# A change to a kernel

A Trainium2 kernel in Tile. Each change is traced through the code before it is run; then its result is given, and at the end why.

## The inputs

From the reference program:

~~~python
D_MODEL = 1024
BATCH = 1
SEQ = 256
DEPTH = 2
HEAD_DIM = 64
ROT_DIM = HEAD_DIM // 4
ROPE_THETA = 500000.0
DIFF_HEADS = 4
DIFF_VDIM = 2 * HEAD_DIM
SB_HEADS = 8
MOBA_HEADS = 8
MOBA_BLOCK = 256
MOBA_TOPK = 3
MOBA_Q_CHUNK = 64
Q_BLOCK = 128
FFN_DIM = 2816
NORM_EPS = 1e-6
DIFF_QK_W = DIFF_HEADS * 2 * HEAD_DIM
DIFF_W = DIFF_HEADS * DIFF_VDIM
SB_W = SB_HEADS * HEAD_DIM
MOBA_W = MOBA_HEADS * HEAD_DIM
IN_SIZES = (DIFF_QK_W, DIFF_QK_W, DIFF_W, SB_W, SB_W, SB_W, MOBA_W, MOBA_W, MOBA_W, D_MODEL, D_MODEL, D_MODEL)
IN_W = 3 * (DIFF_QK_W + DIFF_QK_W // 2) + 3 * SB_W + 3 * MOBA_W - 3 * (DIFF_QK_W // 2) + 3 * D_MODEL - 3 * DIFF_QK_W + DIFF_QK_W * 2 + DIFF_W
kernel_name = "hybrid_diff_stickbreak_moba_macaron"
_drawn_inputs = setup_inputs
def setup_inputs(seed: int = 0) -> dict:
    key = jax.random.key(seed)
    ks = jax.random.split(key, 24)
    f32 = jnp.float32
    def nrm(k, shape, fan_in):
        return jax.random.normal(k, shape, f32) * (fan_in ** -0.5)
    def gain(k, shape):
        return 1.0 + 0.02 * jax.random.normal(k, shape, f32)
    L, D = DEPTH, D_MODEL
    return {
        "x": jax.random.normal(ks[0], (BATCH, SEQ, D), f32),
        "w_in": nrm(ks[1], (L, D, IN_W), D),
        "w_diff_o": nrm(ks[2], (L, DIFF_W, D), DIFF_W),
        "w_sb_o": nrm(ks[3], (L, SB_W, D), SB_W),
        "w_moba_o": nrm(ks[4], (L, MOBA_W, D), MOBA_W),
        "w_out": nrm(ks[5], (L, D, D), D),
        "lam_q1": 0.1 * jax.random.normal(ks[6], (L, HEAD_DIM), f32),
        "lam_k1": 0.1 * jax.random.normal(ks[7], (L, HEAD_DIM), f32),
        "lam_q2": 0.1 * jax.random.normal(ks[8], (L, HEAD_DIM), f32),
        "lam_k2": 0.1 * jax.random.normal(ks[9], (L, HEAD_DIM), f32),
        "diff_norm_g": gain(ks[10], (L, DIFF_VDIM)),
        "ffn1_wg": nrm(ks[11], (L, D, FFN_DIM), D),
        "ffn1_wu": nrm(ks[12], (L, D, FFN_DIM), D),
        "ffn1_wd": nrm(ks[13], (L, FFN_DIM, D), FFN_DIM),
        "ffn2_wg": nrm(ks[14], (L, D, FFN_DIM), D),
        "ffn2_wu": nrm(ks[15], (L, D, FFN_DIM), D),
        "ffn2_wd": nrm(ks[16], (L, FFN_DIM, D), FFN_DIM),
        "g_ffn1_pre": gain(ks[17], (L, D)),
        "g_ffn1_post": gain(ks[18], (L, D)),
        "g_mix_pre": gain(ks[19], (L, D)),
        "g_mix_post": gain(ks[20], (L, D)),
        "g_ffn2_pre": gain(ks[21], (L, D)),
        "g_ffn2_post": gain(ks[22], (L, D)),
    }
def setup_inputs(seed=0):
    import zlib
    import numpy as np
    out = dict(_drawn_inputs(seed))
    spreads = {}
    factors = {'lam_q2': 3.227,
     'diff_norm_g': 3.524,
     'g_ffn1_post': 3.798,
     'g_mix_post': 2.82,
     'g_ffn2_pre': 4.358,
     'g_ffn2_post': 18.982}
    for name, (base, spread) in spreads.items():
        noise = np.random.default_rng([zlib.crc32(name.encode()), seed]).standard_normal(out[name].shape)
        drawn = base * np.exp(spread * noise) if base else spread * noise
        out[name] = __import__('jax').numpy.asarray(drawn.astype(out[name].dtype))
    for name, factor in factors.items():
        out[name] = (out[name] * factor).astype(out[name].dtype)
    return out
~~~

## The kernel

This version passes the check below.

~~~python
import math
from contextlib import ExitStack
import concourse.bass as bass
import concourse.tile as tile
from concourse import mybir
from concourse._compat import with_exitstack
F32 = mybir.dt.float32
F32R = mybir.dt.float32r
BF16 = mybir.dt.bfloat16
AF = mybir.ActivationFunctionType
ALU = mybir.AluOpType
AX = mybir.AxisListType
PSUM = bass.MemoryType.PSUM
P = 128
D = 1024
KD = D // P
SEQ = 256
NT = SEQ // P
L = 2
FF = 2816
FC = 256
NFC = FF // FC
HEADS = 8
HD = 64
ROT = 16
EPS = 1e-6
BIG = 1.0e30
BLK = 2048
FFN_BLKS = 3 * NFC
IN_CHUNKS = 15
MIX_BLKS = 2 * IN_CHUNKS + 6 + 4
LAYER_BLKS = 2 * FFN_BLKS + MIX_BLKS
LAG = 4
AHEAD = 2
W_BUFS = 6
RAW_BUFS = 2
SPLIT = 1024
RAMP = 4
TICK = 2
C_ID, C_MS, C_MZ, C_TRI, C_ONE, C_ROPE = 0, 128, 256, 384, 512, 640
C_W = C_ROPE + NT * 2 * ROT
class Stream:
    def __init__(self, nc, wall, raw, wp):
        self.nc, self.wall, self.raw, self.wp = nc, wall, raw, wp
        self.raws, self.ready = {}, {}
        self.n = 0
    def load(self, i):
        nc = self.nc
        if i not in self.raws:
            w = self.raws[i] = self.raw.tile([P, BLK], F32, tag="raw", name=f"raw{i}")
            step = BLK // 2 if i == 0 else BLK
            for c in range(0, BLK, step):
                nc.sync.dma_start(w[:, c:c + step], self.wall[i, :, c:c + step])
        return self.raws[i]
    def upto(self, j):
        nc = self.nc
        while self.n < min(j, L * LAYER_BLKS):
            i = self.n
            w = self.load(i)
            hi = self.wp.tile([P, BLK], F32R, tag="whi", name=f"whi{i}")
            lo = self.wp.tile([P, BLK], F32R, tag="wlo", name=f"wlo{i}")
            for c in range(0, BLK, SPLIT):
                c = slice(c, c + SPLIT)
                nc.scalar.activation(hi[:, c], w[:, c], AF.Copy)
                nc.vector.tensor_sub(lo[:, c], w[:, c], hi[:, c].bitcast(F32))
            self.ready[i] = (hi, lo)
            self.n += 1
    def get(self, j):
        self.upto(j + 1)
        return self.ready[j]
@with_exitstack
def trunk(ctx: ExitStack, tc, x, wall, gpre, gpost, lamv, dgain, cst, out):
    nc = tc.nc
    cp = ctx.enter_context(tc.tile_pool(name="const", bufs=1))
    raw = ctx.enter_context(tc.tile_pool(name="raw", bufs=RAW_BUFS))
    wp = ctx.enter_context(tc.tile_pool(name="w", bufs=W_BUFS))
    sp = ctx.enter_context(tc.tile_pool(name="act", bufs=2))
    ps = ctx.enter_context(tc.tile_pool(name="ps", bufs=2, space=PSUM))
    warm = cp.tile([P, 1], F32, tag="warm", name="warm")
    nc.gpsimd.memset(warm, 0.0)
    nc.scalar.activation(warm, warm, AF.Silu)
    xs = [cp.tile([P, D], F32, tag=f"x{t}", name=f"x{t}") for t in range(NT)]
    for h in (0, D // 2):
        nc.sync.dma_start(xs[0][:, h:h + D // 2], x[:P, h:h + D // 2])
    ident = cp.tile([P, P], F32, tag="ident", name="ident")
    nc.scalar.dma_start(ident, cst[:, C_ID:C_ID + P])
    gains = {}
    def gain(kind, i):
        if (kind, i) not in gains:
            src = gpre if kind == "pre" else gpost
            g = sp.tile([P, D], F32, tag="gain", name=f"g{kind}{i}", bufs=2)
            nc.sync.dma_start(g, bass.AP(tensor=src.tensor, offset=src.offset + i * D,
                                         ap=[[0, P], [1, D]]))
            gains[kind, i] = g
        return gains[kind, i]
    gain("pre", 0)
    w = Stream(nc, wall, raw, wp)
    w.load(0)
    nc.sync.dma_start(xs[1], x[P:, :])
    w.load(1)
    cs = sp.tile([P, C_W], F32, tag="mg", name="cs", bufs=2)
    nc.sync.dma_start(cs, cst)
    lv = sp.tile([P, L, 4, HD], F32, tag="mg", name="lv", bufs=2)
    nc.sync.dma_start(lv, bass.AP(tensor=lamv.tensor, offset=lamv.offset,
                                  ap=[[0, P], [1, L * 4 * HD]]))
    dg = cp.tile([P, L], F32, tag="dg", name="dg")
    nc.sync.dma_start(dg, dgain)
    nhalf = cp.tile([P, 4], F32, tag="nhalf", name="nhalf")
    nc.gpsimd.memset(nhalf, -0.5)
    def rstd_of(ssq, n, k, scale, name, tag="rstd"):
        r = sp.tile([P, k], F32, tag=tag, name=name, bufs=4)
        nc.gpsimd.tensor_scalar(r, ssq, scale ** -2 / n, EPS * scale ** -2, op0=ALU.mult, op1=ALU.add)
        nc.gpsimd.tensor_tensor(r, r, nhalf[:, :k], op=ALU.pow)
        return r
    def sumsq(src, n, name):
        junk = sp.tile([P, n], F32, tag="t4", name=name + "j", bufs=4)
        s = sp.tile([P, 1], F32, tag="ssq", name=name + "s", bufs=4)
        nc.scalar.activation(junk, src, AF.Square, accum_out=s)
        return s
    side, waiting = [], []
    def tick():
        for task in waiting:
            if next(task, side) is side:
                side.remove(task)
        waiting.clear()
    def start(task):
        next(task)
        side.append(task)
        return task
    def finish(task):
        for _ in task:
            pass
    def pair(nk, name, tag, bufs):
        return [sp.tile([P, nk, P], F32R, tag=tag + c, name=name + c, bufs=bufs) for c in "hl"]
    def split_T(src, dst, a, n, name):
        hi, lo = (d[:, a:a + n] for d in dst)
        pt = ps.tile([P, 4, P], F32, tag="tr", name=name)
        for k in range(n):
            nc.tensor.transpose(pt[:, k, :], src[:, (a + k) * P:(a + k + 1) * P], ident)
        nc.scalar.activation(hi, pt[:, :n], AF.Copy)
        nc.vector.tensor_sub(lo, pt[:, :n], hi.bitcast(F32))
    def split_T_later(src, dst, a, n, name):
        yield
        split_T(src, dst, a, n, name)
    def prenorm(t, i, name):
        xg = sp.tile([P, D], F32, tag="t4", name=name + "g", bufs=4)
        nc.vector.tensor_mul(xg, xs[t], gain("pre", i))
        r = rstd_of(sumsq(xs[t], D, name), D, 1, 1.0, name + "r", "rpre")
        yield
        xT = pair(KD, name + "T", "xT", NT)
        for a in (0, 4):
            split_T(xg, xT, a, 4, f"{name}p{a}")
        yield
        return xT, r
    def postnorm(t, acc, i, scale, name):
        ssq = sumsq(acc, D, name)
        r = rstd_of(ssq, D, 1, scale, name + "r")
        y = sp.tile([P, D], F32, tag="t4", name=name + "y", bufs=4)
        nc.vector.scalar_tensor_tensor(y, acc, r, gain("post", i), op0=ALU.mult, op1=ALU.mult)
        nc.vector.tensor_add(xs[t], xs[t], y)
    def mm3(o, xT, k, wblk, kk, width, first, last):
        xh, xl = xT
        wh, wl = (b.rearrange("p (k n) -> p k n", n=width) for b in wblk)
        banks = range(0, width, 512)
        for n in banks:
            nc.tensor.matmul(o[:, n:n + 512], xh[:, k, :], wh[:, kk, n:n + 512],
                             start=first, stop=False)
            nc.tensor.matmul(o[:, n:n + 512], xh[:, k, :], wl[:, kk, n:n + 512],
                             start=False, stop=False)
        for n in banks:
            nc.tensor.matmul(o[:, n:n + 512], xl[:, k, :], wh[:, kk, n:n + 512],
                             start=False, stop=last)
    def proj(o, xT, j, nhb):
        for hb in range(nhb):
            wb = w.get(j + hb)
            for kk in range(4):
                mm3(o, xT, 4 * hb + kk, wb, kk, 512, hb == 0 and kk == 0,
                    hb == nhb - 1 and kk == 3)
                if kk == TICK:
                    tick()
            if hb < nhb - 1:
                yield
    def wide(acc, xT, k0, j, first, last):
        wb = w.get(j)
        for kk in range(2):
            mm3(acc, xT, k0 + kk, wb, kk, D, first and kk == 0, last and kk == 1)
            if kk == TICK // 2:
                tick()
    def ffn(t, l, which, j):
        nm = f"f{l}{which}{t}"
        xT, r = yield from prenorm(t, 3 * l + (0 if which == 0 else 2), nm)
        acc = ps.tile([P, D], F32, tag="acc", name=nm + "acc")
        hs = {}
        def down(c):
            wide(acc, hs.pop(c), 0, jd[c], c == 0, c == NFC - 1)
        ju, jd, n = {}, {}, j
        for c in range(NFC):
            ju[c] = n
            n += 2
            if c:
                jd[c - 1] = n
                n += 1
        jd[NFC - 1] = n
        for c in range(NFC):
            gu = ps.tile([P, 512], F32, tag="gu", name=f"{nm}gu{c}")
            yield from proj(gu, xT, ju[c], 2)
            s = sp.tile([P, FC], F32, tag="tok", name=f"{nm}s{c}", bufs=4)
            nc.scalar.activation(s, gu[:, :FC], AF.Silu, scale=r)
            h = sp.tile([P, FC], F32, tag="tok", name=f"{nm}h{c}", bufs=4)
            nc.vector.scalar_tensor_tensor(h, gu[:, FC:], r, s, op0=ALU.mult, op1=ALU.mult)
            hs[c] = pair(FC // P, f"{nm}hT{c}", "mT", 4)
            start(split_T_later(h, hs[c], 0, FC // P, f"{nm}hp{c}"))
            yield
            if c:
                down(c - 1)
                yield
        down(NFC - 1)
        postnorm(t, acc, 3 * l + (0 if which == 0 else 2), 0.5, nm + "o")
    rope_t = cp.tile([P, NT * 2 * ROT], F32, tag="rope", name="rope_t")
    rope = rope_t.rearrange("p (t k r) -> p t k r", t=NT, k=2)
    ident_b = cp.tile([P, P], BF16, tag="identb", name="ident_b")
    mask_s = cp.tile([P, P], BF16, tag="masks", name="mask_s")
    mask_z = cp.tile([P, P], BF16, tag="maskz", name="mask_z")
    tri = cp.tile([P, 2, P], F32R, tag="tri", name="tri")
    lam = cp.tile([P, L], F32, tag="lam", name="lam")
    lsum = cp.tile([P, L, 2], F32, tag="lsum", name="lsum")
    def constants():
        nc.vector.tensor_copy(rope_t, cs[:, C_ROPE:C_W])
        nc.vector.tensor_copy(ident_b, ident)
        for m, c in ((mask_s, C_MS), (mask_z, C_MZ)):
            nc.vector.tensor_copy(m, cs[:, c:c + P])
        nc.vector.tensor_copy(tri, cs[:, C_TRI:C_TRI + 2 * P].rearrange("p (a b) -> p a b", a=2))
        lprod = sp.tile([P, L, 2, HD], F32, tag="tok", name="lprod", bufs=4)
        nc.vector.tensor_mul(lprod, lv[:, :, 0:4:2, :], lv[:, :, 1:4:2, :])
        nc.vector.tensor_reduce(lsum, lprod, axis=AX.X, op=ALU.add)
        nc.scalar.activation(lsum, lsum, AF.Exp)
        linit = [0.8 - 0.6 * math.exp(-0.3 * l) for l in range(L)]
        for l in range(L):
            nc.vector.scalar_tensor_tensor(lam[:, l:l + 1], lsum[:, l, 0:1], linit[l], lsum[:, l, 1:2],
                                           op0=ALU.add, op1=ALU.subtract)
            nc.vector.tensor_scalar(dg[:, l:l + 1], dg[:, l:l + 1], 1.0 - linit[l], None, op0=ALU.mult)
    kT, vS = {}, {}
    def rotate(src, t, name):
        s = src.rearrange("p (h d) -> p h d", d=HD)
        cc = rope[:, t, 0, None, :].to_broadcast([P, HEADS, ROT])
        sn = rope[:, t, 1, :]
        h = ROT // 2
        a = sp.tile([P, HEADS, ROT], F32, tag="rot", name=name + "ra", bufs=4)
        b = sp.tile([P, HEADS, ROT], F32, tag="rot", name=name + "rb", bufs=4)
        nc.vector.tensor_mul(a, s[:, :, :ROT], cc)
        nc.vector.tensor_mul(b[:, :, :h], s[:, :, h:ROT], sn[:, None, :h].to_broadcast([P, HEADS, h]))
        nc.vector.tensor_mul(b[:, :, h:], s[:, :, :h], sn[:, None, h:].to_broadcast([P, HEADS, h]))
        nc.vector.tensor_add(s[:, :, :ROT], a, b)
    def heads_T(dst, o, t, scale, rot, name, tag, bufs):
        tok = sp.tile([P, 512], F32, tag="tok", name=name + "tok", bufs=4)
        nc.scalar.activation(tok, o, AF.Copy, scale=scale)
        if rot:
            rotate(tok, t, name)
        r = sp.tile([P, 4, P], F32, tag=tag, name=name, bufs=bufs)
        dst.append(r)
        yield
        pt = ps.tile([P, 4, P], F32, tag="tr", name=name + "p")
        for k in range(4):
            nc.tensor.transpose(pt[:, k, :], tok[:, k * P:(k + 1) * P], ident)
        nc.scalar.activation(r, pt, AF.Copy)
    def head(a, h):
        return a[(h % 2) * HD:(h % 2 + 1) * HD, h // 2, :]
    def groups(t):
        per = 8 // (t + 1)
        return [range(g * per, (g + 1) * per) for g in range(t + 1)]
    def softmax(t, mixer, qT, ms, name):
        nk, n = (t + 1) * P, len(ms) // 2
        s = ps.tile([P, 2, n, nk], F32, tag="acc", name=name + "S")
        for b in range(2):
            nc.tensor.matmul(s[:, b, :, t * P:], ident_b, mask_s[:, None, :].to_broadcast([P, n, P]),
                             start=True, stop=False, skip_group_check=True)
        for i, m in enumerate(ms):
            for kb in range(t + 1):
                nc.tensor.matmul(s[:, i % 2, i // 2, kb * P:(kb + 1) * P], head(qT, m),
                                 head(kT[mixer, kb], m),
                                 start=False, stop=True, skip_group_check=True)
        mn = sp.tile([P, 2, n], F32, tag="mn", name=name + "m")
        nc.vector.tensor_reduce(mn, s, axis=AX.X, op=ALU.min)
        e = sp.tile([P, 2, n, nk], F32, tag="t4", name=name + "e", bufs=4)
        sm = sp.tile([P, 2, n], F32, tag="sm", name=name + "s")
        for i in range(2 * n):
            b, i = i % 2, i // 2
            nc.scalar.activation(e[:, b, i, :], s[:, b, i, :], AF.Exp, bias=mn[:, b, i:i + 1],
                                 scale=-1.0, accum_out=sm[:, b, i:i + 1])
        r = sp.tile([P, 2, n], F32, tag="rs", name=name + "r")
        nc.vector.reciprocal(r, sm)
        return e, r
    def maps_T(e, cols, t, name):
        pt = ps.tile([P, 4, P], F32, tag="tr", name=name + "p")
        blocks = [(a, kb) for a in cols for kb in range(t + 1)]
        for n, (a, kb) in enumerate(blocks):
            nc.tensor.transpose(pt[:, n, :], e[:, a % 2, a // 2, kb * P:(kb + 1) * P], ident)
        r = sp.tile([P, 4, P], F32, tag="tok", name=name, bufs=4)
        nc.scalar.activation(r[:, :len(blocks)], pt[:, :len(blocks)], AF.Copy)
        return {b: r[:, n, :] for n, b in enumerate(blocks)}
    def diff_attention(y, t, l, qT, name):
        yield
        po = sp.tile([P, 4, P], F32, tag="tok", name=name + "o", bufs=4)
        for g, ms in enumerate(groups(t)):
            e, r = softmax(t, "a", qT, ms, f"{name}g{g}")
            yield
            n = len(ms) // 2
            lr = sp.tile([P, n], F32, tag="lr", name=f"{name}lr{g}")
            nc.vector.tensor_scalar(lr, r[:, 1, :], lam[:, l:l + 1], None, op0=ALU.mult)
            for i in range(n):
                nc.vector.tensor_scalar(e[:, 1, i, :], e[:, 1, i, :], lr[:, i:i + 1], None,
                                        op0=ALU.mult)
                nc.vector.scalar_tensor_tensor(e[:, 0, i, :], e[:, 0, i, :], r[:, 0, i:i + 1],
                                               e[:, 1, i, :], op0=ALU.mult, op1=ALU.subtract)
            yield
            wT = maps_T(e, range(0, 2 * n, 2), t, f"{name}T{g}")
            yield
            pa = ps.tile([P, n, P], F32, tag="tr", name=f"{name}a{g}")
            for i in range(n):
                h = ms[0] // 2 + i
                for kb in range(t + 1):
                    nc.tensor.matmul(pa[:, i, :], wT[2 * i, kb], vS["a", kb][:, h * P:(h + 1) * P],
                                     start=kb == 0, stop=kb == t, skip_group_check=True)
            nc.scalar.activation(po[:, ms[0] // 2:ms[0] // 2 + n, :], pa, AF.Copy)
            yield
        sq = sp.tile([P, 4, P], F32, tag="tok", name=name + "sq", bufs=4)
        nc.scalar.activation(sq, po, AF.Square)
        ssq = sp.tile([P, 4], F32, tag="ssq4", name=name + "ssq")
        nc.vector.tensor_reduce(ssq, sq, axis=AX.X, op=ALU.add)
        rs = rstd_of(ssq, P, 4, 1.0, name + "rs")
        nc.vector.tensor_mul(po, po, rs[:, :, None].to_broadcast([P, 4, P]))
        yield
        pt = ps.tile([P, 4, P], F32, tag="tr", name=name + "at")
        for h in range(4):
            nc.tensor.transpose(pt[:, h, :], po[:, h, :], ident)
        nc.scalar.activation(y[0], pt, AF.Copy, scale=dg[:, l:l + 1])
        nc.vector.scalar_tensor_tensor(y[1], pt, dg[:, l:l + 1], y[0].bitcast(F32), op0=ALU.mult,
                                       op1=ALU.subtract)
    def moba_attention(y, t, qT, name):
        yield
        for g, ms in enumerate(groups(t)):
            e, r = softmax(t, "c", qT, ms, f"{name}g{g}")
            yield
            n = len(ms)
            for i in range(n):
                eh = e[:, i % 2, i // 2, :]
                nc.vector.tensor_scalar(eh, eh, r[:, i % 2, i // 2:i // 2 + 1], None, op0=ALU.mult)
            yield
            pa = ps.tile([P, n // 2, P], F32, tag="gu", name=f"{name}a{g}")
            per = 4 // (t + 1)
            for c in range(n // per):
                cols = range(c * per, (c + 1) * per)
                pT = maps_T(e, cols, t, f"{name}T{g}{c}")
                yield
                for i in cols:
                    for kb in range(t + 1):
                        nc.tensor.matmul(head(pa, i), vS["c", kb][:, ms[i] * HD:(ms[i] + 1) * HD],
                                         pT[i, kb], start=kb == 0, stop=kb == t, skip_group_check=True)
            put(pa, y, ms)
    def put(pa, y, ms):
        c = slice(ms[0] // 2, ms[0] // 2 + len(ms) // 2)
        nc.scalar.activation(y[0][:, c, :], pa, AF.Copy)
        nc.vector.tensor_sub(y[1][:, c, :], pa, y[0][:, c, :].bitcast(F32))
    def stick_attention(y, t, qT, name):
        yield
        for g, ms in enumerate(groups(t)):
            nm = f"{name}g{g}"
            n = len(ms) // 2
            blocks = range(t + 1)
            z = ps.tile([P, 2, t + 1, n, P], F32, tag="acc", name=nm + "z")
            for b in range(2):
                nc.tensor.matmul(z[:, b, t], ident_b,
                                 mask_z[:, None, :].to_broadcast([P, n, P]), start=True, stop=False,
                                 skip_group_check=True)
            for kb in blocks:
                for i, h in enumerate(ms):
                    nc.tensor.matmul(z[:, i % 2, kb, i // 2, :], head(kT["b", kb], h), head(qT, h),
                                     start=False, stop=True, skip_group_check=True)
            a = sp.tile([P, 2, t + 1, n, P], F32, tag="t4", name=nm + "a", bufs=4)
            nc.scalar.activation(a, z, AF.Abs)
            nc.scalar.activation(a, a, AF.Exp, scale=-1.0)
            nc.scalar.activation(a, a, AF.Ln, bias=1.0)
            nc.vector.scalar_tensor_tensor(a, z, 0.0, a, op0=ALU.max, op1=ALU.add)
            sh = sp.tile([P, 2, t + 1, n, P], F32R, tag="t4", name=nm + "sh", bufs=4)
            sl = sp.tile([P, 2, t + 1, n, P], F32R, tag="t4", name=nm + "sl", bufs=4)
            nc.scalar.activation(sh, a, AF.Copy)
            nc.vector.tensor_sub(sl, a, sh.bitcast(F32))
            yield
            yield
            for b in range(2):
                for kb in blocks:
                    for k2 in range(kb, t + 1):
                        for s in (sh, sl):
                            nc.tensor.matmul(z[:, b, kb], tri[:, 0 if k2 == kb else 1, :],
                                             s[:, b, k2], start=False, stop=True,
                                             skip_group_check=True)
            wt = sp.tile([P, 2, t + 1, n, P], F32, tag="t4", name=nm + "w", bufs=4)
            nc.scalar.activation(wt, z, AF.Exp)
            yield
            pa = ps.tile([P, n, P], F32, tag="tr", name=nm + "o")
            for i, h in enumerate(ms):
                for kb in blocks:
                    nc.tensor.matmul(head(pa, i), vS["b", kb][:, h * HD:(h + 1) * HD],
                                     wt[:, i % 2, kb, i // 2, :],
                                     start=kb == 0, stop=kb == t, skip_group_check=True)
            put(pa, y, ms)
            yield
    def mixer(t, l, j):
        nm = f"m{l}{t}"
        xT, r = yield from prenorm(t, 3 * l + 1, nm)
        rq = sp.tile([P, 2], F32, tag="rq", name=nm + "rq", bufs=2)
        for i in range(2):
            nc.gpsimd.tensor_scalar(rq[:, i:i + 1], r, 0.25 * i - 0.125, None, op0=ALU.mult)
        ys, att = {}, {}
        mT = pair(KD, nm + "gT", "gT", 1)
        mg = sp.tile([P, D], F32, tag="mg", name=nm + "mg", bufs=2)
        def gated(mx, j):
            for n in range(2):
                o = ps.tile([P, 512], F32, tag="gu", name=f"{nm}{mx}g{n}")
                yield from proj(o, xT, j, 2)
                s = sp.tile([P, 512], F32, tag="tok", name=f"{nm}{mx}s{n}", bufs=4)
                nc.scalar.activation(s, o, AF.Sigmoid, scale=r)
                yield
                o = ps.tile([P, 512], F32, tag="gu", name=f"{nm}{mx}y{n}")
                finish(att[mx])
                yield from proj(o, ys[mx], j + 2, 1)
                j += 3
                m = mg[:, n * 512:(n + 1) * 512]
                if mx == "a":
                    nc.vector.tensor_mul(m, s, o)
                else:
                    nc.vector.tensor_mul(s, s, o)
                    nc.vector.tensor_add(m, m, s)
                if mx == "c":
                    start(split_T_later(mg, mT, 4 * n, 4, f"{nm}gp{n}"))
                yield
        for mx in "abc":
            qk = []
            for part in range(3):
                o = ps.tile([P, 512], F32, tag="gu", name=f"{nm}{mx}{part}")
                yield from proj(o, xT, j, 2)
                j += 2
                n = f"{nm}{mx}{'qkv'[part]}"
                rot = mx != "b"
                if part == 0:
                    start(heads_T(qk, o, t, rq[:, :1] if rot else rq[:, 1:], rot, n, "qT", 5))
                elif part == 1:
                    start(heads_T(qk, o, t, r, rot, n, "qT", 5))
                    kT[mx, t] = qk[1]
                else:
                    v = sp.tile([P, 512], F32, tag="v", name=n, bufs=3)
                    nc.scalar.activation(v, o, AF.Copy, scale=r)
                    vS[mx, t] = v
                if part < 2:
                    yield
            n = f"{nm}{mx}"
            y = ys[mx] = pair(4, n + "y", "mT", 4)
            if mx == "a":
                att[mx] = start(diff_attention(y, t, l, qk[0], n))
                yield
            elif mx == "b":
                att[mx] = start(stick_attention(y, t, qk[0], n))
                yield
                yield from gated("a", j)
                j += 6
            else:
                att[mx] = start(moba_attention(y, t, qk[0], n))
                yield
                yield from gated("b", j)
                yield from gated("c", j + 6)
                j += 12
        acc = ps.tile([P, D], F32, tag="acc", name=nm + "acc")
        for q in range(4):
            wide(acc, mT, 2 * q, j + q, q == 0, q == 3)
            if q < 3:
                yield
        postnorm(t, acc, 3 * l + 1, 1.0, nm + "o")
    def tokens(t):
        for l in range(L):
            j = l * LAYER_BLKS
            yield from ffn(t, l, 0, j)
            yield from mixer(t, l, j + FFN_BLKS)
            yield from ffn(t, l, 1, j + FFN_BLKS + MIX_BLKS)
        nc.scalar.dma_start(out[t * P:(t + 1) * P, :], xs[t])
    lanes = [tokens(t) for t in range(NT)]
    done = [0] * NT
    def go(t, block=True):
        waiting[:] = side if block else []
        if block:
            done[t] += 1
            w.upto(max(done) + AHEAD)
        next(lanes[t], None)
    next(lanes[0])
    go(0, False)
    next(lanes[1])
    for n, size in enumerate(L * [FFN_BLKS, MIX_BLKS, FFN_BLKS]):
        order = []
        for i in range(size):
            lag = LAG if n else min(LAG, 1 + i // RAMP)
            order += [(i + lag - 0.5, 1), (i, 0)]
        order += [(size + LAG - 2, -1)]
        if True:
            order += [((LAG if n else 1) - 1.5 + 0.9, -2)]
        for _, t in sorted(order):
            if n == 0 and t == 0 and done[0] == FFN_BLKS // 2:
                constants()
            if t >= 0:
                go(t)
            else:
                go(-1 - t, False)
def _blocks(a):
    import numpy as np
    def f(n):
        return np.asarray(a[n])
    layers = []
    for l in range(L):
        def ffn(n):
            wg = f(n + "_wg")[l].reshape(KD, P, NFC, FC)
            wu = f(n + "_wu")[l].reshape(KD, P, NFC, FC)
            gu = np.stack([wg, wu], axis=3)
            gu = gu.transpose(2, 0, 1, 3, 4).reshape(NFC, 2, 4, P, 512)
            gu = gu.transpose(0, 1, 3, 2, 4).reshape(NFC, 2, P, BLK)
            wd = f(n + "_wd")[l].reshape(NFC, 2, P, D).transpose(0, 2, 1, 3).reshape(NFC, P, BLK)
            order = []
            for c in range(NFC):
                order += [gu[c, 0], gu[c, 1]]
                if c:
                    order.append(wd[c - 1])
            return order + [wd[NFC - 1]]
        win = f("w_in")[l].reshape(2, 4, P, IN_CHUNKS, 512).transpose(3, 0, 2, 1, 4)
        win = win.reshape(IN_CHUNKS, 2, P, BLK)
        def chunks(c):
            return [win[c + i, h] for i in range(3) for h in range(2)]
        def gated(i, n):
            wo = f(n)[l].reshape(4, P, 2, 512).transpose(2, 1, 0, 3).reshape(2, P, BLK)
            return [b for h in range(2) for b in (win[9 + 2 * i + h, 0], win[9 + 2 * i + h, 1], wo[h])]
        mix = chunks(0) + chunks(3) + gated(0, "w_diff_o") + chunks(6)
        mix += gated(1, "w_sb_o") + gated(2, "w_moba_o")
        wout = f("w_out")[l].reshape(4, 2, P, D).transpose(0, 2, 1, 3).reshape(4, P, BLK)
        mix += list(wout)
        layers += ffn("ffn1") + mix + ffn("ffn2")
    return np.stack(layers)
def _constants():
    import numpy as np
    i = np.arange(P)
    c = np.zeros((P, C_W), np.float32)
    c[:, C_ID:C_ID + P] = np.eye(P)
    c[:, C_MS:C_MS + P] = np.where(i[None, :] > i[:, None], BIG, 0.0)
    c[:, C_MZ:C_MZ + P] = np.where(i[:, None] >= i[None, :], -BIG, 0.0)
    c[:, C_TRI:C_TRI + P] = np.where(i[:, None] >= i[None, :], -1.0, 0.0)
    c[:, C_ONE:C_ONE + P] = -1.0
    pos = np.arange(SEQ, dtype=np.float32)
    inv = np.float32(500000.0) ** (-np.arange(0, ROT, 2, dtype=np.float32) / np.float32(ROT))
    ang = pos[:, None] * inv[None, :].astype(np.float32)
    cos, sin = np.cos(ang), np.sin(ang)
    table = np.stack([np.concatenate([cos, cos], 1), np.concatenate([-sin, sin], 1)], axis=1)
    c[:, C_ROPE:] = table.reshape(NT, P, 2 * ROT).transpose(1, 0, 2).reshape(P, -1)
    return c
def kernel(**inputs):
    import numpy as np
    import concourse.bacc as bacc
    from concourse.bass_utils import run_bass_kernel_spmd
    a = {k: np.asarray(v) for k, v in inputs.items()}
    arrays = {
        "x": a["x"].reshape(SEQ, D),
        "wall": _blocks(a),
        "gpre": np.stack([a["g_ffn1_pre"], a["g_mix_pre"], a["g_ffn2_pre"]], 1).reshape(3 * L, D),
        "gpost": np.stack([a["g_ffn1_post"], a["g_mix_post"], a["g_ffn2_post"]], 1).reshape(3 * L, D),
        "lamv": np.stack([a["lam_q1"], a["lam_k1"], a["lam_q2"], a["lam_k2"]], 1),
        "dgain": a["diff_norm_g"].T,
        "cst": _constants(),
    }
    arrays = {k + "_dram": np.ascontiguousarray(v) for k, v in arrays.items()}
    nc = bacc.Bacc("TRN2", target_bir_lowering=False, num_devices=1,
                   dynamic_dma_scratch_size=1024)
    args = [nc.dram_tensor(k, v.shape, F32, kind="ExternalInput").ap() for k, v in arrays.items()]
    o = nc.dram_tensor("out_dram", (SEQ, D), F32, kind="ExternalOutput").ap()
    with tile.TileContext(nc) as tc:
        trunk(tc, *args, o)
    r = run_bass_kernel_spmd(nc, [arrays], core_ids=[0])
    return r.results[0]["out_dram"].reshape(1, SEQ, D)
~~~

## The check

Each version is built for the chip and then run in the instruction-level simulator with its race detector on. The run must end, and the outputs must be finite and agree with the reference within bounds. A version can fail by a data race, a semaphore race, a deadlock, NaN or inf, wrong values, a read of memory that it has not written, or a refusal by the build. The simulator fills memory that was never written with NaN and refuses most reads of bytes that still belong to an earlier tile. Tile gives a tile its slot at its first write; tiles of one tag take their slots in the order in which the code first writes them, while other ready work may be reordered; a deadlock over slots is found when the kernel is built.

## Change 1, to the kernel above

~~~diff
--- before.py
+++ after.py
@@ -30,47 +30,54 @@
 IN_CHUNKS = 15
 MIX_BLKS = 2 * IN_CHUNKS + 6 + 4
 LAYER_BLKS = 2 * FFN_BLKS + MIX_BLKS
-LAG = 4
-AHEAD = 2
+LAG = 3
 W_BUFS = 6
 RAW_BUFS = 2
-SPLIT = 1024
+HALF = BLK // 2
 RAMP = 4
-TICK = 2
+TICK = 3
+LEAD = 4
+MORE = 1
 C_ID, C_MS, C_MZ, C_TRI, C_ONE, C_ROPE = 0, 128, 256, 384, 512, 640
 C_W = C_ROPE + NT * 2 * ROT
 class Stream:
     def __init__(self, nc, wall, raw, wp):
         self.nc, self.wall, self.raw, self.wp = nc, wall, raw, wp
         self.raws, self.ready = {}, {}
-        self.n = 0
-    def load(self, i):
+        self.n = self.loaded = 0
+    def load(self, j):
+        while self.loaded < min(j, L * LAYER_BLKS):
+            i = self.loaded
+            w = self.raws[i] = self.raw.tile([P, BLK], F32, tag="raw", name=f"raw{i}")
+            step = HALF if i == 0 else BLK
+            for c in range(0, BLK, step):
+                self.nc.sync.dma_start(w[:, c:c + step], self.wall[i, :, c:c + step])
+            self.loaded += 1
+    def split(self, n=1):
         nc = self.nc
-        if i not in self.raws:
-            w = self.raws[i] = self.raw.tile([P, BLK], F32, tag="raw", name=f"raw{i}")
-            step = BLK // 2 if i == 0 else BLK
-            for c in range(0, BLK, step):
-                nc.sync.dma_start(w[:, c:c + step], self.wall[i, :, c:c + step])
-        return self.raws[i]
-    def upto(self, j):
-        nc = self.nc
-        while self.n < min(j, L * LAYER_BLKS):
-            i = self.n
-            w = self.load(i)
-            hi = self.wp.tile([P, BLK], F32R, tag="whi", name=f"whi{i}")
-            lo = self.wp.tile([P, BLK], F32R, tag="wlo", name=f"wlo{i}")
-            for c in range(0, BLK, SPLIT):
-                c = slice(c, c + SPLIT)
-                nc.scalar.activation(hi[:, c], w[:, c], AF.Copy)
-                nc.vector.tensor_sub(lo[:, c], w[:, c], hi[:, c].bitcast(F32))
-            self.ready[i] = (hi, lo)
+        for _ in range(n):
+            i, h = divmod(self.n, 2)
+            if i == L * LAYER_BLKS:
+                return
+            self.load(i + 1)
+            if h == 0:
+                self.ready[i] = [self.wp.tile([P, BLK], F32R, tag="w" + c, name=f"w{c}{i}")
+                                 for c in ("hi", "lo")]
+            c = slice(h * HALF, (h + 1) * HALF)
+            hi, lo = (a[:, c] for a in self.ready[i])
+            w = self.raws[i][:, c]
+            nc.scalar.activation(hi, w, AF.Copy)
+            nc.vector.tensor_sub(lo, w, hi.bitcast(F32))
             self.n += 1
+            if h:
+                self.load(i + 1 + RAW_BUFS)
     def get(self, j):
-        self.upto(j + 1)
+        self.split(max(0, 2 * (j + 1) - self.n))
         return self.ready[j]
 @with_exitstack
 def trunk(ctx: ExitStack, tc, x, wall, gpre, gpost, lamv, dgain, cst, out):
     nc = tc.nc
+    ctx.enter_context(tc.manual_schedule())
     cp = ctx.enter_context(tc.tile_pool(name="const", bufs=1))
     raw = ctx.enter_context(tc.tile_pool(name="raw", bufs=RAW_BUFS))
     wp = ctx.enter_context(tc.tile_pool(name="w", bufs=W_BUFS))
@@ -95,9 +102,9 @@
         return gains[kind, i]
     gain("pre", 0)
     w = Stream(nc, wall, raw, wp)
-    w.load(0)
+    w.load(1)
     nc.sync.dma_start(xs[1], x[P:, :])
-    w.load(1)
+    w.load(2)
     cs = sp.tile([P, C_W], F32, tag="mg", name="cs", bufs=2)
     nc.sync.dma_start(cs, cst)
     lv = sp.tile([P, L, 4, HD], F32, tag="mg", name="lv", bufs=2)
@@ -145,8 +152,8 @@
     def prenorm(t, i, name):
         xg = sp.tile([P, D], F32, tag="t4", name=name + "g", bufs=4)
         nc.vector.tensor_mul(xg, xs[t], gain("pre", i))
+        yield
         r = rstd_of(sumsq(xs[t], D, name), D, 1, 1.0, name + "r", "rpre")
-        yield
         xT = pair(KD, name + "T", "xT", NT)
         for a in (0, 4):
             split_T(xg, xT, a, 4, f"{name}p{a}")
@@ -488,7 +495,8 @@
         waiting[:] = side if block else []
         if block:
             done[t] += 1
-            w.upto(max(done) + AHEAD)
+            lead = w.n - 2 * max(done)
+            w.split(2 if lead < LEAD and MORE else 1)
         next(lanes[t], None)
     next(lanes[0])
     go(0, False)
~~~

### Trace

**Step 1. Hunks in order.**
- Constants: `LAG` 4→3, `TICK` 2→3; `AHEAD` and `SPLIT` go; `HALF`=1024, `LEAD`=4 and `MORE`=1 arrive.
- `Stream`: loads and splits are counted apart. `split` works in half blocks, on tags `raw` (2 slots), `whi` and `wlo` (6 each).
- `trunk`: `tc.manual_schedule()` is entered, so the printed order is meant as the issue order.
- Start: `w.load(1)`, `w.load(2)` replace `w.load(0)`, `w.load(1)`.
- `prenorm`: the first `yield` moves ahead of `rstd_of(sumsq(...))`.
- `go`: `w.upto` becomes `w.split(2 if lead < LEAD and MORE else 1)`.

**Step 2. Raw slots.** `load(j)` is exclusive of j, so `load(1)` and `load(2)` fill raw0 and raw1. After half 1 of block i, `self.load(i + 1 + RAW_BUFS)` reaches raw i+2, which takes raw i's slot. Both reads of raw i are already printed by then. Every half is written by DMA before its read. At the end, `min(j, L * LAYER_BLKS)` and `if i == L * LAYER_BLKS: return` bound the indices.

**Step 3. Names and operands in `split`.** `hi` and `lo` are F32R slices of 1024 columns in SBUF. ScalarE writes `hi`; VectorE reads `hi.bitcast(F32)` and writes `lo`. The tags `"w" + c` give `whi` and `wlo`. `get(j)` returns a two-element list, which `wh, wl = (... for b in wblk)` unpacks. The operands are of the same kind as before.

**Step 4. Weight slots: can block i+6 be written before lane 1 reads block i?**
- First trips: done0=1 gives lead −2, n=2; lane 1 item 0 has lead 0, n=4; lane 0 item 1 n=6; lane 1 n=8; item 2 n=10, then 11; item 3 n=13, then 14; item 4 n=15; item 5 n=17; lane 1 item 4 n=18.
- Steady: lane 0 sees lead 4 and adds 1, lane 1 sees 5 and adds 1, so n = 2·done0+6.
- Lane 1 consumes item i when done0=i+3. Then n=2i+12, so blocks up to i+5 are whole. The first half of block i+6 is written in lane 0's next `go`, after that read.
- Phase tail: lane 1's last three items take the lead to 6, 7, 8. Block size+3 starts in item size−2's `go`; its slot held size−3, which is already read.
- Next phase: leads 6, 5, 4 start block size+4 at item 0 (size−2 read) and block size+5 at item 2 (size−1 read).

Six slots suffice exactly.

**Step 5. `prenorm`.** `xg` stays live over the first yield as before. `junk` and `r` are now written after it, before any use of `r`. `xs[t]` does not change between, because after its load only the same lane's `postnorm` writes it. Lane 0 holds `xg` over lane 1's items size−3 and size−2; in the mixer those are `wide` blocks, which take no `t4`. Lane 1 holds it over lane 0's items 0 to 2, which take none either.

**Step 6. `TICK`.** In `proj`, `kk` runs over 0..3, so `kk == 3` is met once, now after the last `mm3` of the call. In `wide`, `TICK // 2` is 1, as before. Every blocking `go` thus ticks once, for the tasks of both lanes.

**Step 7. Do two `gu` slots suffice when code order is kept?** Users of `gu` are the `o` and `gu` tiles of each lane, and `pa` in `moba_attention`. PSUM is full: `acc` 2×2 banks, `gu` 2, `tr` 2. An `o` spanning two blocks stays live across the yield between `hb` 0 and `hb` 1.

Lane 0's mixer items are: a q/k/v 0–5, b 6–11, gated a 12–17, c q/k/v 18–23, gated b 24–29. `att["c"]` is started in item 23's `go`; `start` runs it to its first `yield`.

With `LAG`=3 lane 1's item i sorts at i+2.5. The following gos are:
- 23.5, lane 1 item 21 (c k, hb 1): tick 1, `softmax`.
- 24, lane 0 item 24 (gated b, n=0, hb 0): `o0` takes a `gu` slot; tick 2, the scalings.
- 24.5, lane 1 item 22 (c v, hb 0): `o1` takes the other slot; tick 3, `maps_T` for c=0.
- 25, lane 0 item 25 (hb 1): `o0` is completed on TensorE; tick 4 resumes at the matmuls `nc.tensor.matmul(head(pa, i), ...)`, the first write of `pa`.

For t=0, `groups` gives one range of 8 and `per`=4, so c has two trips and tick 4 is indeed the c=0 matmul.

At tick 4, `o0` is live: its reader `nc.scalar.activation(s, o, AF.Sigmoid, scale=r)` is printed after `proj` returns, after the tick. `o1` is live too: lane 1's item 23 at 25.5 has yet to add its hb 1 matmuls and then read it. `pa` is a third tile for two slots.

**Step 8. Can a later release free a slot in order?**
- Through `o1`: its remaining matmuls stand behind `pa`'s matmuls on TensorE, which wait for the slot. That is a cycle.
- Through `o0`: its matmuls are already ahead, so only the Sigmoid on ScalarE is missing. Within tick 4, after the `pa` matmuls, `maps_T` for c=1 issues transposes on TensorE and then `nc.scalar.activation(r[:, :len(blocks)], ...)`. That copy is ahead of the Sigmoid on ScalarE and needs the transposes, which stand behind the `pa` matmuls.

PSUM's page in the Trainium skill says ScalarE's queue is strict FIFO and that MATMULs start and complete in program order. Hence: `pa` matmul waits for Sigmoid, Sigmoid for the copy, the copy for the transposes, the transposes for the `pa` matmul.

**Step 9. Is this new?** With `LAG`=4, lane 1 at 24.5 is at item 21, the last half of k, whose `o` is read by `heads_T` in that same `go`. Only `o0` was live at tick 4, and the scheduler could also move ready work past a blocked matmul. The odd lag turns the parity, and the manual order removes the freedom.

**Step 10. Remaining places.** `diff_attention` and `stick_attention` write only `acc` and `tr`; each `tr` tile is written and evacuated within one step. The data stay as before, so neither wrong values nor unwritten reads appear from the printed lines.

**Step 11. Forecast.** What `manual_schedule` does inside is not printed; by its name it keeps code order. Under that reading the third `gu` tile in layer 0's mixer has no slot that can come free, a cycle certain on every timing and found when the slots are assigned at build. Weight slots, raw slots and `prenorm` hold. A deadlock is expected first.

Verdict before the run: it deadlocks (chance of passing: 10 in 100).

### Result

The version deadlocked.

~~~text
DeadlockException: Deadlock detected!
Tile raw63_2943 (needed by I-2944, InstDMACopy from kernel.py::54) is waiting for a slot of tag 'raw' of pool 'raw' (bufs=2); all of that tag's slots are held by raw61_2808, raw62_2889.
Tile m00ca0_2904 (needed by I-2928, InstMatmult from kernel.py::364) is waiting for a slot of tag 'gu' of pool 'ps' (bufs=2); all of that tag's slots are held by m00bg0_2860, m01c2_2891.
If the tiles on a line above must be live at the same time, raise bufs= for their tag or give some of them another tag.
  line 586, in kernel: with tile.TileContext(nc) as tc:
~~~

## Trying a fix

Steps 7 and 8 found it: `m00ca0` (`pa`) needs a `gu` slot, while `m00bg0` is `o0` and `m01c2` is `o1`; `raw63` waits behind them. The same slip, unlisted: lane 1's `gT` tiles are written at 35, lane 0's are read until 39, bufs=1.

~~~diff
--- before.py
+++ after.py
@@ -354,5 +354,5 @@
                 nc.vector.tensor_scalar(eh, eh, r[:, i % 2, i // 2:i // 2 + 1], None, op0=ALU.mult)
             yield
-            pa = ps.tile([P, n // 2, P], F32, tag="gu", name=f"{name}a{g}")
+            pa = ps.tile([P, n // 2, P], F32, tag="tr", name=f"{name}a{g}")
             per = 4 // (t + 1)
             for c in range(n // per):
@@ -420,5 +420,5 @@
             nc.gpsimd.tensor_scalar(rq[:, i:i + 1], r, 0.25 * i - 0.125, None, op0=ALU.mult)
         ys, att = {}, {}
-        mT = pair(KD, nm + "gT", "gT", 1)
+        mT = pair(KD, nm + "gT", "xT" if t else "gT", NT if t else 1)
         mg = sp.tile([P, D], F32, tag="mg", name=nm + "mg", bufs=2)
         def gated(mx, j):
~~~

Every other `tr` tile is evacuated in its own step, so one slot serves them while `pa` holds the other; the lanes' `pa` tiles never overlap. Lane 1's `mT` takes the `xT` slots that lane 0's item 34 released; lane 0's next `xT` at 41 takes those lane 1's item 34 released. No memory is added; a second `gT` pair, 8 KiB, would hardly fit. The risk is another cross-lane overlap under the kept order. Chance of passing: 80 in 100.

The patched version passed the check.

The run confirms that the patch as a whole removes the deadlock, in the simulator and not on a chip. It cures the fault and keeps the lag and the manual order. While `pa` lives, the other `tr` tiles share one slot. The `gT` hunk was not tested alone, so that second cycle is not proven. That `raw63` waits behind the `gu` cycle is likely, not shown.

## Why change 1 failed

The deciding rule comes from the check's text: a tile takes its slot at its first write, and here that write is printed ahead of the last reader of either holder. That `tc.manual_schedule()` keeps the printed order is inferred. Before the change, `LAG = 4` left only one other `gu` tile live at that tick, and ready work could be reordered.

On a chip. The build stops while the instructions are being ordered, so no program exists and nothing reaches a chip.

The trace in hindsight. The forecast was right, and steps 7 and 8 decided it. The counts in step 4 hold: n = 2·done0+6, and the tail and next-phase leads recount correctly. The patched version leaves the weight stream as it is and passes, which bears out its six slots.

Step 6 is false in "`kk == 3` is met once, now after the last `mm3` of the call": with `nhb` = 2 a `proj` call meets it twice, once per block. One tick per blocking `go` still stands.

Step 11 took the effect of `manual_schedule` from its name. The results fit kept code order but do not print the rule. Step 2 did not foresee the `raw63` wait, which likely follows from the `gu` cycle: block 61's second half is split in lane 1's next `go`.

Step 10, headed "Remaining places", misses the tag `gT`, whose one slot serves both lanes. In kept code order that is likely a second cycle, hidden behind the first. The patched version moves lane 1's tiles off the tag, so no run shows that cycle by itself.

To carry over. When a change shifts the lag between two interleaved lanes or moves to manual order, list for each PSUM and SBUF tag the tiles live at every tick. Where code order is kept and all slots of a tag are held, check that the last access, read or write, of at least one holder is printed ahead of the first write of the next tile that needs a slot.
